# A change to a kernel

A Trainium2 kernel in Tile. Each change is traced through the code before it is run; then its result is given, and at the end why.

## The inputs

From the reference program:

~~~python
D_MODEL = 2048
BATCH = 1
SEQ = 256
DEPTH = 1
N_FOX_HEADS = 8
FOX_HEAD_DIM = D_MODEL // 16
FOX_WIDTH = N_FOX_HEADS * FOX_HEAD_DIM
N_MLSTM_HEADS = 4
MLSTM_V_DIM = D_MODEL // 8
MLSTM_QK_DIM = MLSTM_V_DIM // 2
MLSTM_WIDTH = N_MLSTM_HEADS * MLSTM_V_DIM
MLSTM_QK_WIDTH = N_MLSTM_HEADS * MLSTM_QK_DIM
MIX_WIDTH = FOX_WIDTH + MLSTM_WIDTH
CONV_WIDTH = 4
D_FF = ((8 * D_MODEL // 3 + 255) // 256) * 256
Q_BLOCK = 128
MLSTM_CHUNK = 64
N_ADA = 9
ALPHA = (2 * DEPTH) ** 0.25
BETA = (8 * DEPTH) ** -0.25
LN_EPS = 1e-5
COL_FOX_Q = 0
COL_FOX_K = COL_FOX_Q + FOX_WIDTH
COL_FOX_V = COL_FOX_K + FOX_WIDTH
COL_FOX_F = COL_FOX_V + FOX_WIDTH
COL_MLSTM_Q = COL_FOX_F + N_FOX_HEADS
COL_MLSTM_K = COL_MLSTM_Q + MLSTM_QK_WIDTH
COL_MLSTM_V = COL_MLSTM_K + MLSTM_QK_WIDTH
COL_MLSTM_I = COL_MLSTM_V + MLSTM_WIDTH
COL_MLSTM_F = COL_MLSTM_I + N_MLSTM_HEADS
COL_MLSTM_O = COL_MLSTM_F + N_MLSTM_HEADS
IN_WIDTH = COL_MLSTM_O + MLSTM_WIDTH
_drawn_inputs = setup_inputs
def setup_inputs(seed: int = 0) -> dict:
    key = jax.random.key(seed)
    ks = jax.random.split(key, 24)
    f32 = jnp.float32
    def nrm(k, shape, s):
        return jax.random.normal(k, shape, f32) * s
    D = D_MODEL
    return {
        'x': nrm(ks[0], (BATCH, SEQ, D), 1.0),
        'c': nrm(ks[1], (BATCH, D), 1.0),
        'w_ada': nrm(ks[2], (DEPTH, D, N_ADA * D), 0.1 * D ** -0.5),
        'b_ada': nrm(ks[3], (DEPTH, N_ADA * D), 0.01),
        'ffn1_w_in': nrm(ks[4], (DEPTH, D, 2 * D_FF), D ** -0.5),
        'ffn1_w_out': nrm(ks[5], (DEPTH, D_FF, D), BETA * D_FF ** -0.5),
        'ln1_g': 1.0 + nrm(ks[6], (DEPTH, D), 0.05),
        'ln1_b': nrm(ks[7], (DEPTH, D), 0.02),
        'w_in': nrm(ks[8], (DEPTH, D, IN_WIDTH), D ** -0.5),
        'fox_f_bias': jnp.linspace(1.0, 6.0, N_FOX_HEADS, dtype=f32)[None, :] + nrm(ks[9], (DEPTH, N_FOX_HEADS), 0.1),
        'mlstm_conv_w': nrm(ks[10], (DEPTH, CONV_WIDTH, 2 * MLSTM_QK_WIDTH), CONV_WIDTH ** -0.5),
        'mlstm_conv_b': nrm(ks[11], (DEPTH, 2 * MLSTM_QK_WIDTH), 0.02),
        'mlstm_i_bias': nrm(ks[12], (DEPTH, N_MLSTM_HEADS), 0.1),
        'mlstm_f_bias': jnp.linspace(3.0, 6.0, N_MLSTM_HEADS, dtype=f32)[None, :] + nrm(ks[13], (DEPTH, N_MLSTM_HEADS), 0.1),
        'mlstm_norm_g': 1.0 + nrm(ks[14], (DEPTH, MLSTM_WIDTH), 0.05),
        'w_out': nrm(ks[15], (DEPTH, MIX_WIDTH, D), BETA * MIX_WIDTH ** -0.5),
        'ln2_g': 1.0 + nrm(ks[16], (DEPTH, D), 0.05),
        'ln2_b': nrm(ks[17], (DEPTH, D), 0.02),
        'ffn2_w_in': nrm(ks[18], (DEPTH, D, 2 * D_FF), D ** -0.5),
        'ffn2_w_out': nrm(ks[19], (DEPTH, D_FF, D), BETA * D_FF ** -0.5),
        'ln3_g': 1.0 + nrm(ks[20], (DEPTH, D), 0.05),
        'ln3_b': nrm(ks[21], (DEPTH, D), 0.02),
    }
def setup_inputs(seed=0):
    import zlib
    import numpy as np
    out = dict(_drawn_inputs(seed))
    spreads = {}
    factors = {'b_ada': 5.098,
     'mlstm_conv_b': 7.331,
     'mlstm_i_bias': 200.0,
     'mlstm_norm_g': 6.076,
     'ln2_b': 2.802,
     'ln3_b': 2.772}
    for name, (base, spread) in spreads.items():
        noise = np.random.default_rng([zlib.crc32(name.encode()), seed]).standard_normal(out[name].shape)
        drawn = base * np.exp(spread * noise) if base else spread * noise
        out[name] = __import__('jax').numpy.asarray(drawn.astype(out[name].dtype))
    for name, factor in factors.items():
        out[name] = (out[name] * factor).astype(out[name].dtype)
    return out
~~~

## The kernel

This version passes the check below. Parts that the changes do not touch are left out, as marked.

~~~python
from contextlib import ExitStack, contextmanager
import concourse.bass as bass
import concourse.tile as tile
from concourse import mybir
from concourse._compat import with_exitstack
F32 = mybir.dt.float32
F32R = mybir.dt.float32r
AF = mybir.ActivationFunctionType
ALU = mybir.AluOpType
AX = mybir.AxisListType
PSUM = bass.MemoryType.PSUM
P = 128
T = 256
D = 2048
KD = D // P
DFF = 5632
KF = DFF // P
ALPHA = 2.0 ** 0.25
EPS = 1e-5
NFH = 8
NMH = 4
MV = 256
C_FQ, C_FK, C_FV = 0, 1024, 2048
C_MQ, C_MK, C_MV, C_MO = 3080, 3592, 4104, 5136
QK_SCALE = 128.0 ** -0.5
NEG = -1.0e30
# ... lines 27 to 34 left out
):
    nc = tc.nc
    V, S, G_, PE, SP = nc.vector, nc.scalar, nc.gpsimd, nc.tensor, nc.sync
    cst = ctx.enter_context(tc.tile_pool(name="cst", bufs=1))
    wp = ctx.enter_context(tc.tile_pool(name="wp", bufs=1))
    def gap(pool, nbytes, name):
        pool.tile([P, nbytes // 4], F32, tag=name, name=name)
    wp.tile([P, 4, 520], F32, tag="raw", bufs=3, name="raw_place")
    gap(wp, 320, "gap_hi")
    wp.tile([P, 1024], F32R, tag="hi", bufs=6, name="hi_place")
    wp.tile([P, 10], F32, tag="sums", bufs=4, name="sums_place")
    wp.tile([P, 2, 3], F32, tag="nm", bufs=4, name="nm_place")
    wp.tile([P, 1024], F32R, tag="lo", bufs=6, name="lo_place")
    ap = ctx.enter_context(tc.tile_pool(name="ap", bufs=1))
    sm = ctx.enter_context(tc.tile_pool(name="sm", bufs=2))
    pm = ctx.enter_context(tc.tile_pool(name="pm", bufs=5, space=PSUM))
    pa = ctx.enter_context(tc.tile_pool(name="pa", bufs=3, space=PSUM))
    def mm_tile(name):
        return pm.tile([P, 512], F32, tag="mm", name=name)
    def aux_tile(name):
        return pa.tile([P, 512], F32, tag="aux", name=name)
    ident = cst.tile([P, P], F32, name="ident")
# ... lines 57 to 59 left out
    tri = ap.tile([P, 2 * P], F32, tag="ahi", name="tri")
# ... lines 61 to 63 left out
    trir = cst.tile([P, 2 * P], F32R, name="trir")
# ... lines 65 to 67 left out
    crow = ap.tile([KD, P], F32, tag="alo", name="crow")
    SP.dma_start(crow, c[0].rearrange("(k p) -> k p", p=P))
    res = cst.tile([P, 2, D], F32, name="res")
    for a in range(2):
        SP.dma_start(res[:, a, :], x[0, a * P:(a + 1) * P, :])
    csil = cst.tile([P, KD], F32, name="csil")
# ... lines 74 to 76 left out
    bcol = cst.tile([P, 9, KD], F32, name="bcol")
    mhalf = cst.tile([P, 8], F32, name="mhalf")
    G_.memset(mhalf, -0.5)
    def load_bcol():
        brow = ap.tile([72, 2, P], F32, tag="ahi", name="brow")
        SP.dma_start(brow, b_ada[0].rearrange("(h r p) -> r h p", h=2, p=P))
        bps = aux_tile("bps")
        for i in range(2):
            PE.transpose(bps[:, i * 72:(i + 1) * 72], brow[:, i, :], ident[:72, :72])
        V.tensor_copy(bcol.rearrange("p v k -> p (v k)"), bps[:, :144])
        for v in (1, 4, 7):
            V.tensor_scalar_add(bcol[:, v, :], bcol[:, v, :], 1.0)
    gbias = cst.tile([P, 16], F32, name="gbias")
    hcol = cst.tile([P, 8, 6], F32, name="hcol")
    def load_mixer_smalls():
        hrow = ap.tile([6, 1024], F32, tag="acc", name="hrow")
# ... lines 93 to 106 left out
    def pinned():
        with ExitStack() as s:
            for i in pin.values():
                s.enter_context(tc.issue_after(i))
            yield
    def split(src, hi, lo):
        S.copy(hi, src)
        return V.tensor_tensor(out=lo, in0=src, in1=hi.bitcast(F32), op=ALU.subtract)
    scsh = cst.tile([P, 9, KD], F32, name="scsh")
    gate = cst.tile([P, D], F32, name="gate")
    def pair_cols(v, j):
        return w_ada[0, :, v * D:(v + 2) * D].rearrange("k (v n) -> k v n", v=2)[:, :, j * 512:(j + 1) * 512]
    def ada_acc(acc, raw, k):
        if k == 0:
            V.tensor_scalar_mul(acc, raw, csil[:, k:k + 1])
        else:
            V.scalar_tensor_tensor(out=acc, in0=raw, scalar=csil[:, k:k + 1], in1=acc,
                                   op0=ALU.mult, op1=ALU.add)
    def ada_split(acc, tag):
        ahi = ap.tile([P, 512], F32R, tag="ahi", name=f"ahi{tag}")
        alo = ap.tile([P, 512], F32R, tag="alo", name=f"alo{tag}")
        split(acc, ahi, alo)
        return ahi, alo
    def ada_sum(parts, tag):
        bc = aux_tile(f"bc{tag}")
        for i in range(2):
            PE.matmul(bc, onesr, parts[i], start=i == 0, stop=i == 1)
        return bc
    def ada_pair(v, js):
        for j in js:
            src = pair_cols(v, j)
            acc = ap.tile([P, 2, 512], F32, tag="acc", name=f"acc{v}_{j}")
            for k in range(KD):
                raw = ap.tile([P, 2, 512], F32, tag="araw", bufs=2, name=f"ar{v}_{j}_{k}")
# ... lines 141 to 143 left out
            for i in range(2):
# ... lines 145 to 148 left out
                dg = ap.tile([P, 4, P], F32, tag="alo", name=f"dg{v}_{j}_{i}")
# ... lines 150 to 154 left out
    def ada_gate(v, s):
        for j in range(2):
            c0 = v * D + j * 1024
            acc = ap.tile([P, 1024], F32, tag="acc", name=f"acc{v}_{j}")
            for k in range(KD):
                raw = ap.tile([P, 1024], F32, tag="araw", bufs=2, name=f"ar{v}_{j}_{k}")
# ... lines 161 to 175 left out
    PAUSE = 1
    def ada_queue(*parts):
        def gen():
            for p in parts:
                yield from p
                parts_done[0] += 1
                yield PAUSE
        ada_left["g"] = gen()
    parts_done = [0]
    owed = [0]
    def pump(n):
        owed[0] += n
        while owed[0] >= 1:
            with pinned():
                got = next(ada_left["g"], 0)
            if got is PAUSE:
                break
            owed[0] -= 1
    def need(n):
        while parts_done[0] < n and next(ada_left["g"], 0) != 0:
            owed[0] = 0
    def rsqrt(dst, vv):
        n = vv.shape[-1]
        gap(sm, n * 4, f"rq{n}")
        G_.tensor_tensor(out=dst, in0=vv, in1=mhalf[:, :n], op=ALU.pow)
    def together(*gens):
        gens = list(gens)
        while gens:
            gens = [g for g in gens if next(g, 0) is None]
    def row_std(mv, rs, st):
        V.bn_aggr(mv, st)
        yield
        V.tensor_scalar_add(mv[:, 1:2], mv[:, 1:2], EPS)
        yield
        rsqrt(rs, mv[:, 1:2])
        yield
    def small(n, tag, name):
        return (wp if tag == "sums" else sm).tile([P, n], F32, tag=tag, bufs=4, name=name)
    def stat_tile(tag):
        return sm.tile([P, 4, 6], F32, tag="st", bufs=6, name=f"st_{tag}")
    seq = [0]
    def ntag():
        seq[0] += 1
        return str(seq[0])
    def modulate_both(v, j, rs, xT):
        xf = npool.tile([P, 4, T], F32, tag="xf", name=f"xf{ntag()}")
# ... lines 222 to 242 left out
    def modulate_tile(v, a, k0, nk, rs, xT, xs=None, on_v=False):
        ts_ = slice(a * P, (a + 1) * P)
        n = npool.tile([P, nk * P], F32, tag="n", bufs=2, name=f"n_{ntag()}")
# ... lines 246 to 255 left out
        xf = npool.tile([P, nk, P], F32, tag="xf" if xs is None else "xe", bufs=2 if xs is None else 6,
# ... lines 257 to 268 left out
        hi, lo = (x[:, k0:k0 + nk, ts_] for x in xT)
        S.copy(hi, xf)
        yield
        yield V.tensor_tensor(out=lo, in0=xf, in1=hi.bitcast(F32), op=ALU.subtract)
    def new_xT(tag):
        return (xp.tile([P, KD, T], F32R, name=f"xhi_{tag}"), xp.tile([P, KD, T], F32R, name=f"xlo_{tag}"))
    def load_w(src, nk, w, name, by_parts=False, behind=None, into=None):
        raw = wp.tile([P, nk, w], F32, tag="raw", bufs=3, name=f"raw_{name}")
# ... lines 277 to 280 left out
        for q in range(nk // h):
# ... lines 282 to 293 left out
            hi = wp.tile([P, h, w], F32R, tag="hi", bufs=6, name=f"hi_{name}{q}")
            lo = wp.tile([P, h, w], F32R, tag="lo", bufs=6, name=f"lo_{name}{q}")
# ... lines 296 to 301 left out
    def mm3(o, ah, al, bh, bl, start, stop):
        PE.matmul(o, ah, bh, start=start, stop=False)
        PE.matmul(o, ah, bl, start=False, stop=False)
        PE.matmul(o, al, bh, start=False, stop=stop)
    def cols_form_a(src, c0, outs, xT, name, npump, halves=(0, 1)):
        xhi, xlo = xT
        for kh in halves:
            for k8, hi, lo in load_w(src[kh * 1024:(kh + 1) * 1024, c0:c0 + 256], 8, 256, f"{name}_{kh}"):
                k = kh * 8 + k8
                for f in range(2):
                    fs = slice(f * P, (f + 1) * P)
                    mm3(outs[f], hi[:, fs], lo[:, fs], xhi[:, k, :], xlo[:, k, :],
                        k == 8 * halves[0], k == 8 * halves[-1] + 7)
            npump()
    def ffn_in(w, xT, hT, j0, tag, npump):
        for j in range(j0, DFF // 256):
            ps = [mm_tile(f"gu_{tag}{j}_{f}") for f in range(2)]
            for gu in range(2):
                last = gu and j == DFF // 256 - 1
                cols_form_a(w, gu * DFF + j * 256, [p[:, gu * T:(gu + 1) * T] for p in ps], xT,
                            f"{tag}i{j}_{gu}", (lambda: None) if last else npump)
            for f in range(2):
                sg = sm.tile([P, T], F32, tag="sg", bufs=2, name=f"sg_{tag}{j}_{f}")
                S.activation(sg, ps[f][:, :T], AF.Silu)
                pin["h"] = V.tensor_tensor(out=hT[:, 2 * j + f, :], in0=sg, in1=ps[f][:, T:], op=ALU.mult).ins
        for _ in range(2):
            npump()
    def out_proj(w, rows, nk, tag, npump, finish, before=None, turned=False, spare=None):
        st = [stat_tile(f"{tag}{a}") for a in range(2)]
        nheld = 4 if spare else 3
        col = 0
        late = []
        def catch_up(n):
            while n and late:
                if next(late[0], 0) == 0:
                    late.pop(0)
                else:
                    n -= 1
        for width in (1024, 512, 512):
            nb, kn = width // 512, 2048 // width
            nu = nk // kn
            us = list(range(nu))
            if turned:
                us = us[nu // 2:] + us[nu // 4:nu // 2] + us[:nu // 4]
            ps = {(a, b): mm_tile(f"o_{tag}{col}{a}{b}") for b in range(nb) for a in range(2)}
            lastg = col + width == D
            held = []
            def products(a, args):
                ts_ = slice(a * P, (a + 1) * P)
                for k, hh, hl, hi, lo in args:
                    for b in range(nb):
                        mm3(ps[a, b], hh[:, ts_], hl[:, ts_], hi[:, b * 512:(b + 1) * 512],
                            lo[:, b * 512:(b + 1) * 512], k == us[0] * kn, k == us[-1] * kn + kn - 1)
            def add_up(a, ps=ps, col=col, bs=range(nb)):
                for b in bs:
                    cs = slice(col + b * 512, col + (b + 1) * 512)
                    r = res[:, a, cs]
                    V.tensor_tensor(out=ps[a, b], in0=ps[a, b], in1=gate[:, cs], op=ALU.mult)
                    yield
                    V.scalar_tensor_tensor(out=r, in0=r, scalar=ALPHA, in1=ps[a, b],
                                           op0=ALU.mult, op1=ALU.add)
                    yield
                    V.bn_stats(st[a][:, col // 512 + b, :], r)
                    yield
# ... lines 366 to 389 left out
            if lastg:
                catch_up(99)
                finish(lambda a: products(a, held), add_up, st)
            else:
                col += width
    def ln_params(g, b, tag):
        lg = lnp.tile([P, D], F32, tag="lg", name=f"lg_{tag}")
        lb = lnp.tile([P, D], F32, tag="lb", name=f"lb_{tag}")
        SP.dma_start(lg, g.to_broadcast([P, D]))
        SP.dma_start(lb, b.to_broadcast([P, D]))
        return lg, lb
# ... lines 401 to 440 left out
    def boundary(add_up, st, lgb, v, tag, xT, entry, nk, raws):
# ... lines 442 to 446 left out
        def w_hi():
            k = len(ws)
            hi = wp.tile([P, 1024], F32R, tag="hi", bufs=6, name=f"hi_{tag}e{k}")
            S.copy(hi, raws[k // 2][:, k % 2, :])
            ws.append((k, hi, wp.tile([P, 1024], F32R, tag="lo", bufs=6, name=f"lo_{tag}e{k}")))
        def w_lo(k):
            V.tensor_tensor(out=ws[k][2], in0=raws[k // 2][:, k % 2, :], in1=ws[k][1].bitcast(F32), op=ALU.subtract)
# ... lines 454 to 526 left out
            def first(a, j):
                r = res[:, a, j * 1024:(j + 1) * 1024]
                V.scalar_tensor_tensor(out=r, in0=r, scalar=mv[a][:, 0:1], in1=lgb[0][:, j * 1024:(j + 1) * 1024],
                                       op0=ALU.subtract, op1=ALU.mult)
            def second(a, c0, c1):
                r = res[:, a, c0:c1]
                V.scalar_tensor_tensor(out=r, in0=r, scalar=rs[a], in1=lgb[1][:, c0:c1], op0=ALU.mult, op1=ALU.add)
                SP.dma_start(out[0, a * P:(a + 1) * P, c0:c1], r)
# ... lines 535 to 547 left out
        def split_products(a, k, hi, lo, start, stop):
            ts_ = slice(a * P, (a + 1) * P)
            for b in range(2):
                bs = slice(b * 512, (b + 1) * 512)
                mm3(ps[a, b], xT[0][:, k, ts_], xT[1][:, k, ts_], hi[:, bs], lo[:, bs], start, stop)
# ... lines 553 to 566 left out
    def entry_of(load, got, u0, u1):
        for u in range(u0, u1):
            got[u] = []
            for item in load(u):
                got[u].append(item)
                yield
    R_F, R_IN, R_OUT, R_MX, R_A, R_B = 1.25, 1.2, 1, 1.42, 1.05, .6
    NP = 2
    right = dict(side="right")
    def at(rate):
        return lambda: pump(rate)
    NE = 24
    class Rows:
        def __init__(self, early, late):
            self.parts = early, late
        def __getitem__(self, key):
            p, f, t = key
            a, b = (f.start, f.stop) if isinstance(f, slice) else (f, f + 1)
            assert b <= NE or a >= NE
            r = self.parts[a >= NE][p, a % NE if a < NE else a - NE:b if b <= NE else b - NE, t]
            return r if isinstance(f, slice) else r[:, 0, :]
    hp = tc.alloc_tile_pool(name="hp1", bufs=1)
    h_late = hp.tile([P, KF - NE, T], F32, name="hT1b")
    h0 = [hp.tile([P, 2, T], F32R, name=f"h0_{i}") for i in range(2)]
    hp_early = tc.alloc_tile_pool(name="hp1e", bufs=1)
    hT = Rows(hp_early.tile([P, NE, T], F32, name="hT1a"), h_late)
    ep = tc.alloc_tile_pool(name="ep1", bufs=1)
    xp = tc.alloc_tile_pool(name="xp1", bufs=1, **right)
    npool = tc.alloc_tile_pool(name="np1", bufs=1, **right)
    xT = new_xT("f1")
    W1 = ffn1_w_in[0]
    def first_columns(j, acc, mb, ws, shifts=None):
        cps = aux_tile(f"cp{j}"), mm_tile(f"cq{j}")
        def column(q):
            cp = cps[q % 2][:, q:q + 2]
            qs = slice(q * P, (q + 1) * P)
            for v in range(2):
                if shifts is None:
                    PE.matmul(cp[:, v:v + 1], acc[:, v, qs], ones[:, 0:1], start=True, stop=True)
                elif v:
                    PE.matmul(cp[:, 1:2], acc[:, qs], ones[:, 0:1], start=True, stop=True)
                else:
                    PE.matmul(cp[:, 0:1], shifts[:, qs], ones[0:1, 0:1], start=True, stop=True)
            k = 4 * j + q
            V.tensor_tensor(out=scsh[:, 0:2, k:k + 1], in0=cp.unsqueeze(2), in1=bcol[:, 0:2, k:k + 1], op=ALU.add)
# ... lines 612 to 623 left out
    def first_ada0(ws):
        src = pair_cols(0, 0)
        acc = gate[:, :512]
        part = mm_tile("row0")
        shifts = ap.tile([P, 2, 512], F32, tag="acc", name="shifts")[0:1, 0, :]
        spots = [hT[:, 4 * i:4 * i + 4, :].rearrange("p f t -> p (f t)") for i in range(KF // 4)] + [gate[:, 1024:]]
        spots = [r.rearrange("p (v n) -> p v n", v=2) for r in spots]
        for k in range(KD):
            if k in (12, 13):
                raw = ap.tile([P, 2, 512], F32, tag="araw", bufs=2, name=f"ar0_0_{k}")
            elif k == 14:
                next(ws)
                raw = ep.tile([P, 2, 512], F32, tag="aw", name=f"ar0_0_{k}")
# ... lines 637 to 654 left out
    def first_ada(j):
        src = pair_cols(0, j)
        if j % 2:
            acc = ap.tile([P, 2, 512], F32, tag="acc", name=f"acc0_{j}")
        else:
            acc = gate[:, :1024].rearrange("p (v n) -> p v n", v=2)
        for k in range(KD):
            where, tag, n = (ep, "aw", 1) if k % 3 == 2 else (ap, "araw", 2)
            raw = where.tile([P, 2, 512], F32, tag=tag, bufs=n, name=f"ar0_{j}_{k}")
# ... lines 664 to 677 left out
    NS = 12
    def first_part(f0, f1):
        if f0 < KF:
            return hT[:, f0:f1, :]
        return gate[:, 1024 + (f0 - KF) * T:1024 + (f1 - KF) * T].rearrange("p (f t) -> p f t", t=T)
    def first_w(j, i):
        c0 = (i % 2) * DFF + i // 2 * 512
        for k, hi, lo in load_w(W1[j * 512:(j + 1) * 512, c0:c0 + 512], 4, 512, f"s{j}_{i}",
                                not i + j):
            yield 4 * j + k, hi, lo
    def first_in(j, i, ws):
# ... lines 689 to 697 left out
        for b, ps in enumerate(pss):
# ... lines 699 to 704 left out
            if j == 3 and gu:
                for f in range(f0, f0 + 2):
                    sg = sm.tile([P, T], F32, tag="sg", bufs=2, name=f"sgs{f}")
# ... lines 708 to 710 left out
    def ws_halves():
        it = first_w(0, 0)
        for _ in range(2):
            ws.extend(next(it) for _ in range(2))
            yield
# ... lines 716 to 739 left out
                    s.enter_context(tc.issue_after(x_cast[0]))
                    s.enter_context(tc.issue_after(pin["x"]))
                first_in(j, i, ws if i + j == 0 else first_w(j, i))
            for _ in range((2, 1, 2, 1, 2, 2, 1, 2, 1, 2, 1, 0)[i] if j < 3 else i not in (4, 9, 11)):
                with pinned():
                    next(fa, 0)
            if j == 3 and i > 2:
                pump(R_F)
    npool.release()
    ep.release()
    ffn_in(W1, xT, hT, NS, "f1", at(R_IN))
    xp.release()
    lnp = tc.alloc_tile_pool(name="ln1", bufs=1, **right)
    lgb = ln_params(ln1_g, ln1_b, "1")
    for t in ("hhi", "hlo"):
        lnp.tile([P, 2, T], F32R, tag=t, bufs=6, name=f"{t}_place")
    gap(lnp, 320, "gap_h")
    need(1)
    W = w_in[0]
    def mo_raw(u):
        raw = wp.tile([P, 2, 1024], F32, tag="raw", bufs=3, name=f"raw_mo{u}")
        SP.dma_start(raw, W[u * 256:(u + 1) * 256, C_MO:C_MO + 1024].rearrange("(k p) n -> p k n", p=P))
        return raw
    def mo_load(u):
        for k, hi, lo in load_w(W[u * 256:(u + 1) * 256, C_MO:C_MO + 1024], 2, 1024, f"mo_{u}", u == 3):
            yield 2 * u + k, hi, lo
    ent = {}
    def finish1(products, add_up, st):
        need(2)
        products(0)
        products(1)
        ent["dead"].release()
        hp.release()
        ent["xp"] = tc.alloc_tile_pool(name="xp2", bufs=1)
        gap(ent["xp"], 544, "gap_x")
        ent["np"] = tc.alloc_tile_pool(name="np2", bufs=1)
        ent["f"] = (add_up, st)
    def h_rows(k):
        if first:
            hhi, hlo = first.pop()
        else:
            hhi = lnp.tile([P, 2, T], F32R, tag="hhi", bufs=6, name=f"hh{ntag()}")
            hlo = lnp.tile([P, 2, T], F32R, tag="hlo", bufs=6, name=f"hl{ntag()}")
        split(hT[:, k:k + 2, :], hhi, hlo)
        return [(hhi[:, q, :], hlo[:, q, :]) for q in range(2)]
    first = [h0]
    def dead_rows():
        hp_early.release()
        ent["dead"] = dp = tc.alloc_tile_pool(name="dead", bufs=1)
        his, los = ([dp.tile([P, 2, 512], F32R, name=f"d{x}{q}") for q in range(2)] for x in ("hi", "lo"))
        for i in range(2):
            first.append([dp.tile([P, 2, T], F32R, name=f"d{x}{i}") for x in ("hh", "hl")])
        return [(his[q], [los[q]]) for q in range(2)]
    out_proj(ffn1_w_out[0], h_rows, KF, "f1", at(R_OUT), finish1, spare=dead_rows)
    xp, npool = ent["xp"], ent["np"]
    xT = new_xT("mx")
    raws = [mo_raw(u) for u in range(3)]
    mow = {}
    fence, _, xs, ws = boundary(*ent["f"], lgb, 3, "1", xT, entry_of(mo_load, mow, 3, 6), KD, raws)
    lnp.release()
    def sigmoid_table():
        q = sm.tile([P, 1], F32, tag="rq1", name="rq_table")
        tc.keep_in_program_order(S.activation(q, mhalf[:, :1], AF.Sigmoid))
    mps = {(a, b): mm_tile(f"mo{a}{b}") for a in range(2) for b in range(2)}
    with tc.issue_after(fence.ins):
        cols_1024(raws, xs, ws, mow, mo_load, mps, xT, at(R_MX), 0, 8, sigmoid_table)
    npool.release()
    xhi, xlo = xT
    mx = tc.alloc_tile_pool(name="mx", bufs=1, **right)
    yF = mx.tile([P, NFH, T], F32, tag="yF", name="yF")
    def m_tile(name, dt=F32):
        return mx.tile([P, 2, MV + 2], dt, tag="m", bufs=9, name=name)
    yM = [m_tile(f"yM{h}") for h in range(NMH)]
    og = [m_tile(f"og{h}") for h in range(NMH)]
    mask2 = mx.tile([P, 2 * P], F32, name="mask2")
    G_.memset(mask2, 0.0)
    G_.affine_select(out=mask2[:, P:], in_=mask2[:, P:], compare_op=ALU.is_ge, fill=NEG, base=0,
                     pattern=[[-1, P]], channel_multiplier=1)
    side = []
    done = set()
    def advance(n):
        for g in list(side):
            if n == 0:
                break
            got = next(g, 0)
            if got == 0:
                side.remove(g)
            n -= got is not True
    def until(names):
        while not done.issuperset(names):
            advance(NP)
    def step():
        pump(R_MX)
        advance(NP)
    def wait(names):
        while not done.issuperset(names):
            yield True
    emptied = [None]
    def cols_form_b(c0, col, ws, use, name):
        ps = {(a, b): mm_tile(f"b_{name}{col}{a}{b}") for b in range(len(ws)) for a in range(2)}
        cb = [sum(ws[:b]) for b in range(len(ws) + 1)]
        for u in range(4):
            for k4, hi, lo in load_w(W[u * 512:(u + 1) * 512, c0 + col:c0 + col + cb[-1]], 4, cb[-1],
                                     f"{name}{col}_{u}", behind=emptied[0] if u else None):
                k = u * 4 + k4
                for a in range(2):
                    ts_ = slice(a * P, (a + 1) * P)
                    for b in range(len(ws)):
                        bs = slice(cb[b], cb[b + 1])
                        mm3(ps[a, b][:, :ws[b]], xhi[:, k, ts_], xlo[:, k, ts_], hi[:, bs], lo[:, bs],
                            k == 0, k == KD - 1)
            step()
        for b in range(len(ws)):
            for a in range(2):
                emptied[0] = use(col + cb[b], a, ps[a, b], ws[b]).ins
    def log_sigmoid(dst, src):
        ab = sm.tile([P, 2, 12], F32, tag="ab", bufs=1, name="ab")
        V.scalar_tensor_tensor(out=ab, in0=src, scalar=-1.0, in1=src, op0=ALU.mult, op1=ALU.max)
        S.activation(ab, ab, AF.Exp, scale=-1.0)
        S.activation(ab, ab, AF.Ln, bias=1.0)
        V.tensor_scalar_min(dst, src, 0.0)
        V.tensor_tensor(out=dst, in0=dst, in1=ab, op=ALU.subtract)
    def cumsum_col(dst, lf, n, tag):
        ps = aux_tile(f"cc_{tag}")
        PE.matmul(ps[:, 0:n], triu1[:, :P], lf[:, 0, :], start=True, stop=True)
        PE.matmul(ps[:, n:2 * n], ones, lf[:, 0, :], start=True, stop=False)
        PE.matmul(ps[:, n:2 * n], triu1[:, :P], lf[:, 1, :], start=False, stop=True)
        V.tensor_copy(dst, ps[:, :2 * n].rearrange("p (a n) -> p a n", a=2))
    def form_a_four(c0, name, before_last=lambda: None):
        ps = [mm_tile(f"pr_{name}{i}") for i in range(2)]
        for u in range(4):
            if u == 3:
                before_last()
            for k4, hi, lo in load_w(W[u * 512:(u + 1) * 512, c0:c0 + 512], 4, 512, f"{name}{u}"):
                k = 4 * u + k4
                for f in range(4):
                    fs = slice(f * P, (f + 1) * P)
                    mm3(ps[f // 2][:, f % 2 * T:(f % 2 + 1) * T], hi[:, fs], lo[:, fs], xhi[:, k, :], xlo[:, k, :],
                        k + f % 2 == 0, k + f % 2 == KD)
            step()
        return [ps[f // 2][:, f % 2 * T:(f % 2 + 1) * T] for f in range(4)]
    gz = mx.tile([P, 2, 16], F32, name="gz")
    def use_fv(col, a, ps, w):
        wv = min(w, 1024 - col)
        out_ = S.copy(yF[:, col // P:(col + wv) // P, a * P:(a + 1) * P],
                      ps[:, :wv].rearrange("p (h n) -> p h n", n=P))
        if wv < w:
            out_ = S.copy(gz[:, a, 0:8], ps[:, wv:w])
            V.tensor_tensor(out=gz[:, a, 0:8], in0=gz[:, a, 0:8], in1=gbias[:, 0:8], op=ALU.add)
        return out_
    lg = mx.tile([P, 2, 12], F32, name="lg")
    ccol = mx.tile([P, 2, 12], F32, name="ccol")
    fcol, mcol = ccol[:, :, 0:8], ccol[:, :, 8:12]
    LO = 32
    nfrow = mx.tile([P, T], F32R, name="nfrow")
    ng = mx.tile([P, T], F32R, name="ng")
    lg2 = mx.tile([P, 2, LO + 8], F32, name="lg2")
    acol = mx.tile([P, 2, LO + 4], F32, name="acol")
    for t in (nfrow.bitcast(F32), ng.bitcast(F32), lg2, acol):
        G_.memset(t, 0.0)
    rowsel = mx.tile([P, 8], F32R, name="rowsel")
    V.tensor_tensor(out=rowsel, in0=ident[:, :8], in1=ident[:, LO:LO + 8], op=ALU.add)
    def sel(h):
        return rowsel[:, h:h + 1].to_broadcast([P, P])
    def fox_head(qs, h):
        yield from wait(["gates"])
        lps = aux_tile(f"lps{h}")
        s = mx.tile([P, 3 * P], F32, tag="s", bufs=2, name=f"s{h}")
        nm = wp.tile([P, 2, 3], F32, tag="nm", bufs=4, name=f"nm{h}")
        for qt in range(2):
            cs = slice(qt * P, P + qt * T)
            nk = P * (qt + 1)
            PE.matmul(lps[:, cs], qs[:, 0, qt * P:(qt + 1) * P], qs[:, 1, :nk], start=True, stop=False)
            PE.matmul(lps[:, cs], sel(h), nfrow[:, :nk], start=False, stop=True)
        cols = [slice(0, P), slice(P, 3 * P)]
        with tc.manual_schedule(engines={mybir.EngineType.DVE}):
            for qt, cs in enumerate(cols):
                V.scalar_tensor_tensor(out=s[:, cs], in0=lps[:, cs], scalar=fcol[:, qt, h:h + 1],
                                       in1=mask2[:, T - P * (qt + 1):], op0=ALU.add, op1=ALU.add)
            for qt, cs in enumerate(cols):
                V.tensor_reduce(out=nm[:, qt, 0:1], in_=s[:, cs], axis=AX.X, op=ALU.max, negate=True)
        for qt, cs in enumerate(cols):
            S.activation(s[:, cs], s[:, cs], AF.Exp, bias=nm[:, qt, 0:1], accum_out=nm[:, qt, 1:2])
        for qt, cs in enumerate(cols):
            V.reciprocal(nm[:, qt, 2:3], nm[:, qt, 1:2])
            S.mul(s[:, cs], s[:, cs], nm[:, qt, 2:3])
        done.add(f"qs{h}")
        yield
        tps = aux_tile(f"ptp{h}")
        for i in range(3):
            PE.transpose(tps[:, i * P:(i + 1) * P], s[:, i * P:(i + 1) * P], ident)
        if h in (2, 3):
            pT = mx.tile([P, 2, T + 4], F32, tag="u", bufs=2, name=f"pT{h}").rearrange("p a t -> p (a t)")
        else:
            pT = mx.tile([P, 3 * P], F32, tag="pT", bufs=2, name=f"pT{h}")
        S.copy(pT[:, :3 * P], tps[:, :3 * P])
        yield
        if h < 4:
            yield from wait(["fv0"])
        yps = aux_tile(f"yps{h}")
        PE.matmul(yps[:, :T], yF[:, h, :P], pT[:, :T], start=True, stop=False)
        PE.matmul(yps[:, P:T], yF[:, h, P:], pT[:, T:3 * P], start=False, stop=True)
        S.copy(yF[:, h, :], yps[:, :T])
        done.add(f"row{h}")
        yield
    for h in range(NMH):
        V.memset(yM[h][:, :, MV:], 1.0)
    def use_mv(col, a, ps, w):
        wv = min(w, 1024 - col)
        for i in range(0, wv, MV):
            out_ = S.copy(yM[(col + i) // MV][:, a, :MV], ps[:, i:i + MV])
        if wv < w:
            S.copy(gz[:, a, 12:16], ps[:, wv:wv + 4])
            out_ = S.copy(gz[:, a, 8:12], ps[:, wv + 4:w])
            V.tensor_tensor(out=gz[:, a, 8:12], in0=gz[:, a, 8:12], in1=gbias[:, 12:16], op=ALU.add)
            V.tensor_tensor(out=gz[:, a, 12:16], in0=gz[:, a, 12:16], in1=gbias[:, 8:12], op=ALU.add)
        return out_
    nacol = mx.tile([P, 2, 4], F32, name="nacol")
    em = mx.tile([P, 2, 4], F32, name="em")
    gp = [mx.tile([LO + 4, P + T], F32, name=f"gp{i}") for i in range(2)]
    def gates():
        log_sigmoid(lg, gz[:, :, 0:12])
        yield
        cumsum_col(ccol, lg, 12, "g")
        for i in (0, LO):
            V.tensor_copy(lg2[:, :, i:i + 8], lg[:, :, 0:8])
        ps = aux_tile("frow")
        PE.matmul(ps[:LO + 8, :T], lg2[:, 0, :], triu1, start=True, stop=False)
        PE.matmul(ps[:LO + 8, P:T], lg2[:, 1, :], triu1[:, :P], start=False, stop=True)
        S.mul(nfrow[:LO + 8], ps[:LO + 8, :T], -1.0)
        low = nfrow[LO:LO + 8]
        V.scalar_tensor_tensor(out=low, in0=ps[LO:LO + 8, :T], scalar=-1.0, in1=low.bitcast(F32),
                               op0=ALU.mult, op1=ALU.subtract)
        for i in (0, LO):
            V.tensor_tensor(out=acol[:, :, i:i + 4], in0=gz[:, :, 12:16], in1=mcol, op=ALU.subtract)
        V.tensor_scalar_mul(nacol, acol[:, :, 0:4], -1.0)
        yield
        aps = aux_tile("aps")
        for a in range(2):
            PE.transpose(aps[:LO + 4, a * P:(a + 1) * P], acol[:, a, :], ident)
        for i in range(2):
            V.memset(gp[i][:, :P], 0.0)
        V.tensor_scalar_max(gp[0][:, P:], aps[:LO + 4, :T], 0.0)
        for i in range(8):
            sh = 1 << i
            V.tensor_tensor(out=gp[(i + 1) % 2][:, P:], in0=gp[i % 2][:, P:],
                            in1=gp[i % 2][:, P - sh:P + T - sh], op=ALU.max)
        S.copy(ng[:LO + 4], gp[0][:, P:])
        low = ng[LO:LO + 4]
        V.tensor_tensor(out=low, in0=gp[0][LO:, P:], in1=low.bitcast(F32), op=ALU.subtract)
        for _ in range(4):
            yield
        gps = aux_tile("gps")
        for a in range(2):
            PE.transpose(gps[:, a * 4:(a + 1) * 4], gp[0][:4, P + a * P:P + (a + 1) * P], ident[:4, :4])
        V.tensor_tensor(out=em, in0=mcol, in1=gps[:, :8].rearrange("p (a n) -> p a n", a=2), op=ALU.add)
        S.activation(em, em, AF.Exp, scale=-1.0)
        done.add("gates")
        yield
    def conv_part(us, os_, i):
        for h, o in enumerate(os_):
            hc = hcol[:, 4 * i + h, :]
            u, y = us[h // 2][:, h % 2, :], o[:, i, :]
            S.activation(y, u[:, 4:4 + T], AF.Identity, bias=hc[:, 4:5], scale=hc[:, 3:4])
            for jj in range(3):
                V.scalar_tensor_tensor(out=y, in0=u[:, 1 + jj:1 + jj + T], scalar=hc[:, jj:jj + 1], in1=y,
                                       op0=ALU.mult, op1=ALU.add)
            if h % 2:
                yield
        for o in os_:
            S.activation(o[:, i, :], o[:, i, :], AF.Silu)
            if i:
                S.mul(o[:, 1, :], o[:, 1, :], QK_SCALE)
        if i:
            q = sm.tile([P, 1], F32, tag="rq1", name="rq_exp")
            S.activation(q, os_[3][:, 1, 0:1], AF.Exp, scale=0.0)
        done.add(f"conv{i}")
        yield
    ss = mx.tile([P, 2, NMH], F32, name="ss")
    def hm(h):
        return yM[h][:, :, :MV]
    def mlstm_head(o, h):
        yield from wait(["gates", "conv1"])
        qm, km = o[:, 0, :], o[:, 1, :]
        gb = aux_tile(f"gb{h}")
        sps = [aux_tile(f"sps{h}")[:, :T], gb[:, T:T + P]]
        dm = mx.tile([P, T + P], F32, tag="dm", bufs=2, name=f"dm{h}")
        PE.matmul(gb[:, :T], sel(h), ng, start=True, stop=True)
        for i in range(2):
            PE.matmul(sps[i], km[:, i * P:(i + 1) * P], qm[:, i * P:], start=True, stop=True)
        for i in range(2):
            d = dm[:, i * T:T + i * P]
            S.activation(d, gb[:, i * P:T], AF.Relu, bias=nacol[:, i, h:h + 1])
            S.activation(d, d, AF.Exp, scale=-1.0)
            V.tensor_tensor(out=d[:, :P], in0=d[:, :P], in1=triu1[:, :P], op=ALU.mult)
            V.tensor_tensor(out=d, in0=sps[i], in1=d, op=ALU.mult)
        done.add(f"o{h}")
        yield
        yield True
        nps = [aux_tile(f"nps{h}{tt}") for tt in range(2)]
        for tt in range(2):
            PE.matmul(nps[tt][:, :MV + 1], dm[:, tt * P:(tt + 1) * P], yM[h][:, 0, :MV + 1],
                      start=True, stop=tt == 0)
        PE.matmul(nps[1][:, :MV + 1], dm[:, T:], yM[h][:, 1, :MV + 1], start=False, stop=True)
        for tt in range(2):
            dn = sm.tile([P, 2], F32, tag="dn", bufs=4, name=f"dn{h}{tt}")
            V.scalar_tensor_tensor(out=dn[:, 0:1], in0=nps[tt][:, MV:MV + 1], scalar=-1.0, in1=em[:, tt, h:h + 1],
                                   op0=ALU.mult, op1=ALU.max)
            V.tensor_tensor(out=dn[:, 0:1], in0=nps[tt][:, MV:MV + 1], in1=dn[:, 0:1], op=ALU.max)
            V.reciprocal(dn[:, 1:2], dn[:, 0:1])
            S.mul(hm(h)[:, tt, :], nps[tt][:, :MV], dn[:, 1:2])
            S.activation(nps[tt][:, :MV], hm(h)[:, tt, :], AF.Square, accum_out=ss[:, tt, h:h + 1])
        done.add(f"head{h}")
        yield
    rr = mx.tile([P, 8], F32, name="rr")
    def mlstm_rms():
        yield from wait([f"head{h}" for h in range(NMH)])
        V.tensor_scalar(out=ss, in0=ss, scalar1=1.0 / MV, scalar2=EPS, op0=ALU.mult, op1=ALU.add)
        rsqrt(rr, ss.rearrange("p a n -> p (a n)"))
        done.add("rms")
        yield
    m_parts = {}
    def mlstm_out(h):
        yield from wait(["rms"])
        for tt in range(2):
            o = og[h][:, tt, :MV]
            V.scalar_tensor_tensor(out=o, in0=hm(h)[:, tt, :], scalar=rr[:, tt * 4 + h:tt * 4 + h + 1],
                                   in1=o, op0=ALU.mult, op1=ALU.mult)
        yield
        yp = aux_tile(f"ytp{h}")
        for tt in range(2):
            for b in range(2):
                PE.transpose(yp[:, b * T + tt * P:b * T + (tt + 1) * P],
                             og[h][:, tt, b * P:(b + 1) * P], ident)
        his, los = (m_tile(f"y{i}_{h}", F32R) for i in "hl")
        for b in range(2):
            hi, lo = m_parts[h, b] = his[:, b, :MV], los[:, b, :MV]
            y, g = yp[:, b * T:(b + 1) * T], hcol[:, 2 * h + b, 5:6]
            S.activation(hi, y, AF.Copy, scale=g)
            V.scalar_tensor_tensor(out=lo, in0=y, scalar=g, in1=hi.bitcast(F32), op0=ALU.mult, op1=ALU.subtract)
            done.add(f"row{8 + 2 * h + b}")
        yield
    for a in range(2):
        for h in range(NMH):
            emptied[0] = S.activation(og[h][:, a, :MV], mps[a, h // 2][:, h % 2 * MV:(h % 2 + 1) * MV],
                                      AF.Sigmoid).ins
    cols_form_b(C_FV, 512, [256, 264], use_fv, "fv")
    cols_form_b(C_MV, 512, [256, 264], use_mv, "mv")
    side.append(gates())
    cols_form_b(C_MV, 0, [512], use_mv, "mv")
    def new_qk(name, before):
        until(before)
        return mx.tile([P, 2, T], F32, tag="qk", bufs=4, name=name)
    def fox_heads(h0, name, before):
        qs = {}
        def queries():
            for h in range(h0, h0 + 4):
                qs[h] = new_qk(f"qs{h}", before(h))
                S.mul(qs[h][:, 0, :], psq[h - h0], QK_SCALE)
        psq = form_a_four(C_FQ + h0 * P, f"f{name}")
        psk = form_a_four(C_FK + h0 * P, f"f{name}k", queries)
        for h in range(h0, h0 + 4):
            S.copy(qs[h][:, 1, :], psk[h - h0])
            side.append(fox_head(qs[h], h))
    fox_heads(4, "b", lambda h: ())
    for i, c0 in enumerate((C_MQ, C_MK)):
        ps = form_a_four(c0, f"m{i}")
        if i:
            until(["conv0"])
        us = [mx.tile([P, 2, T + 4], F32, tag="u", bufs=2, name=f"u_{i}_{h}") for h in range(2)]
        for u in us:
            V.memset(u[:, :, 0:4], 0.0)
        for h in range(NMH):
            S.copy(us[h // 2][:, h % 2, 4:], ps[h])
        if i == 0:
            os_ = [new_qk(f"o_{h}", [f"qs{h + 4}"]) for h in range(NMH)]
        side.append(conv_part(us, os_, i))
    side += [mlstm_head(o, h) for h, o in enumerate(os_)]
    side.append(mlstm_rms())
    side += [mlstm_out(h) for h in range(NMH)]
    fox_heads(0, "a", lambda h: [f"o{h}"])
    cols_form_b(C_FV, 0, [512], use_fv, "fv")
    done.add("fv0")
    xp.release()
    lnp = tc.alloc_tile_pool(name="ln2", bufs=1)
    lgb = ln_params(ln2_g, ln2_b, "2")
    def before(k):
        until([f"row{i}" for i in (k, k + 1)])
        if k == 2:
            need(4)
    gap(lnp, 224, "gap_y")
    yhi, ylo = (lnp.tile([P, NFH, T], F32R, name=f"y{i}") for i in ("hi", "lo"))
    def y_rows(k):
        if k >= 8:
            return [m_parts[(k - 8) // 2, b] for b in range(2)]
        hi, lo = yhi[:, k:k + 2, :], ylo[:, k:k + 2, :]
        if f"parts{k}" not in done:
            split(yF[:, k:k + 2, :], hi, lo)
            done.add(f"parts{k}")
        return [(hi[:, q, :], lo[:, q, :]) for q in range(2)]
    W2 = ffn2_w_in[0]
    def gu_raw(u):
        raw = wp.tile([P, 2, 2, 512], F32, tag="raw", bufs=3, name=f"raw_gu{u}")
        src = W2[u * 256:(u + 1) * 256, :].rearrange("k (g n) -> k g n", g=2)[:, :, :512]
        for k in range(2):
            SP.dma_start(raw[:, k], src[k * P:(k + 1) * P])
        return raw.rearrange("p k g n -> p k (g n)")
    def gu_load(u):
        raw = gu_raw(u)
        for k in range(2):
            hi = wp.tile([P, 1024], F32R, tag="hi", bufs=6, name=f"hi_gu{u}{k}")
            lo = wp.tile([P, 1024], F32R, tag="lo", bufs=6, name=f"lo_gu{u}{k}")
            for b in range(2):
                bs = slice(b * 512, (b + 1) * 512)
                split(raw[:, k, bs], hi[:, bs], lo[:, bs])
            yield 2 * u + k, hi, lo
    def finish2(products, add_up, st):
        products(0)
        products(1)
        mx.release()
        ent["xp"] = tc.alloc_tile_pool(name="xp3", bufs=1, **right)
        ent["np"] = tc.alloc_tile_pool(name="np3", bufs=1, **right)
        ent["f"] = (add_up, st)
    def dead_heads():
        hi = mx.tile([P, 2, 2, 512], F32R, tag="yF", name="yw")
        lo = [mx.tile([P, 1, 512], F32R, tag="qk", bufs=4, name=f"yw{k}") for k in range(4)]
        return [(hi[:, q], lo[2 * q:2 * q + 2]) for q in range(2)]
    out_proj(w_out[0], y_rows, KD, "mx", step, finish2, before, True, dead_heads)
    xp, npool = ent["xp"], ent["np"]
    xT = new_xT("f2")
    raws = [gu_raw(u) for u in range(3)]
    guw = {}
    fence, mr2, xs, ws = boundary(*ent["f"], lgb, 6, "2", xT, entry_of(gu_load, guw, 3, 4), 8, raws)
    lnp.release()
    gups = {(a, g): mm_tile(f"ge{g}{a}") for a in range(2) for g in range(2)}
    with tc.issue_after(fence.ins):
        cols_1024(raws, xs, ws, guw, gu_load, gups, xT, at(R_A), 0, 4)
    npool.release()
    hp = tc.alloc_tile_pool(name="hp2", bufs=1)
    hT = hp.tile([P, KF, T], F32, name="hT2")
    first.append([hp.tile([P, 2, T], F32R, name=f"h1_{i}") for i in range(2)])
    npool = tc.alloc_tile_pool(name="np4", bufs=1, **right)
    def part(a, g):
        i = 36 + 4 * a + 2 * g
        return hT[:, i:i + 2, :].rearrange("p f t -> p (f t)")
    for a in range(2):
        for g in range(2):
            S.copy(part(a, g), gups[a, g])
    def half_in(j, kh, tag):
        ps = [mm_tile(f"{tag}{j}_{f}") for f in range(2)]
        for gu in range(2):
            cols_form_a(W2, gu * DFF + j * 256, [p[:, gu * T:(gu + 1) * T] for p in ps], xT,
                        f"{tag}{j}_{gu}", at(R_B if kh else R_A), (kh,))
        return ps
    def late_features(i, n):
        need(n)
        mb = modulate_both(6, i, mr2, xT)
        next(mb)
        return mb
    for j in range(2, 10):
        if j == 8:
            for _ in mb:
                pass
        if j == 7:
            mb = late_features(2, 5)
        ps = half_in(j, 0, "fh")
        for f in range(2):
            i = 2 * j + f
            S.copy(hT[:, i, :], ps[f][:, :T])
            S.copy(hT[:, i + 16, :], ps[f][:, T:])
    mb = late_features(3, 6)
    gups = {(a, g): mm_tile(f"gf{g}{a}") for a in range(2) for g in range(2)}
    cols_1024([], {}, [], {}, gu_load, gups, xT, at(R_B), 4, 8, lambda: [None for _ in mb])
    for a in range(2):
        for g in range(2):
            V.tensor_tensor(out=part(a, g), in0=part(a, g), in1=gups[a, g], op=ALU.add)
        S.activation(part(a, 0), part(a, 0), AF.Silu)
        V.tensor_tensor(out=part(a, 0), in0=part(a, 0), in1=part(a, 1), op=ALU.mult)
    for j in range(2, 10):
        ps = half_in(j, 1, "fs")
        if j == 2:
            for a in range(2):
                tp = aux_tile(f"tpe{a}")
                for q in range(4):
                    PE.transpose(tp[:, q * P:(q + 1) * P], part(a, 0)[:, q * P:(q + 1) * P], ident)
                S.copy(hT[:, 0:4, a * P:(a + 1) * P], tp.rearrange("p (k t) -> p k t", k=4))
        for f in range(2):
            i = 2 * j + f
            g, u = hT[:, i, :], hT[:, i + 16, :]
            V.tensor_tensor(out=g, in0=g, in1=ps[f][:, :T], op=ALU.add)
            V.tensor_tensor(out=u, in0=u, in1=ps[f][:, T:], op=ALU.add)
            sg = sm.tile([P, T], F32, tag="sg", bufs=2, name=f"sgf{i}")
            S.activation(sg, g, AF.Silu)
            V.tensor_tensor(out=g, in0=sg, in1=u, op=ALU.mult)
    npool.release()
    ffn_in(W2, xT, hT, 10, "f2", at(R_B))
    need(7)
    xp.release()
    lnp = tc.alloc_tile_pool(name="ln3", bufs=1, **right)
    lgb = ln_params(ln3_g, ln3_b, "3")
    for t in ("hhi", "hlo"):
        lnp.tile([P, 2, T], F32R, tag=t, bufs=6, name=f"{t}_place")
    gap(lnp, 320, "gap_h")
    def finish3(products, add_up, st):
        to_out(products, add_up, st, lgb)
    out_proj(ffn2_w_out[0], h_rows, KF, "f2", at(R_B), finish3)
    hp.release()
    lnp.release()
_INS = ['x', 'c', 'w_ada', 'b_ada', 'ffn1_w_in', 'ffn1_w_out', 'ln1_g', 'ln1_b', 'w_in', 'fox_f_bias',
        'mlstm_conv_w', 'mlstm_conv_b', 'mlstm_i_bias', 'mlstm_f_bias', 'mlstm_norm_g', 'w_out',
        'ln2_g', 'ln2_b', 'ffn2_w_in', 'ffn2_w_out', 'ln3_g', 'ln3_b']
_OUTS = [((1, 256, 2048), 'float32')]
def kernel(**inputs):
    import numpy as _np
    import concourse.bacc as _bacc
    import concourse.tile as _tile
    from concourse import mybir as _mybir
    from concourse.bass_utils import run_bass_kernel_spmd as _run
    nc = _bacc.Bacc("TRN2", target_bir_lowering=False, num_devices=1)
    arrays, args = {}, []
    for name in _INS:
        a = _np.ascontiguousarray(inputs[name])
        arrays[f"in_{name}_dram"] = a
        args.append(nc.dram_tensor(f"in_{name}_dram", a.shape, _mybir.dt.from_np(a.dtype), kind="ExternalInput").ap())
    for i, (shape, dtype) in enumerate(_OUTS):
        dt = _mybir.dt.from_np(_np.dtype(dtype))
        args.append(nc.dram_tensor(f"out_{i}_dram", shape, dt, kind="ExternalOutput").ap())
    with _tile.TileContext(nc) as tc:
        layer_kernel(tc, *args)
    r = _run(nc, [arrays], core_ids=[0])
    return r.results[0]["out_0_dram"]
~~~

## The check

Each version is built for the chip and then run in the instruction-level simulator with its race detector on. The run must end, and the outputs must be finite and agree with the reference within bounds. A version can fail by a data race, a semaphore race, a deadlock, NaN or inf, wrong values, a read of memory that it has not written, or a refusal by the build. The simulator fills memory that was never written with NaN and refuses most reads of bytes that still belong to an earlier tile. Tile gives a tile its slot at its first write; tiles of one tag take their slots in the order in which the code first writes them, while other ready work may be reordered; a deadlock over slots is found when the kernel is built.

## Change 1, to the kernel above

~~~diff
--- before.py
+++ after.py
@@ -901,10 +901,13 @@
     V.tensor_tensor(out=rowsel, in0=ident[:, :8], in1=ident[:, LO:LO + 8], op=ALU.add)
     def sel(h):
         return rowsel[:, h:h + 1].to_broadcast([P, P])
+    def earlier(h, n):
+        n = (h - 4) % 8 - n
+        return [(n + 4) % 8] if n >= 0 else []
     def fox_head(qs, h):
-        yield from wait(["gates"])
+        yield from wait(["gates"] + [f"turned{e}" for e in earlier(h, 3)])
         lps = aux_tile(f"lps{h}")
-        s = mx.tile([P, 3 * P], F32, tag="s", bufs=2, name=f"s{h}")
+        s = mx.tile([P, 3 * P], F32, tag="s", bufs=3, name=f"s{h}")
         nm = wp.tile([P, 2, 3], F32, tag="nm", bufs=4, name=f"nm{h}")
         for qt in range(2):
             cs = slice(qt * P, P + qt * T)
@@ -925,6 +928,7 @@
             S.mul(s[:, cs], s[:, cs], nm[:, qt, 2:3])
         done.add(f"qs{h}")
         yield
+        yield from wait([f"row{e}" for e in earlier(h, 2)])
         tps = aux_tile(f"ptp{h}")
         for i in range(3):
             PE.transpose(tps[:, i * P:(i + 1) * P], s[:, i * P:(i + 1) * P], ident)
@@ -933,6 +937,7 @@
         else:
             pT = mx.tile([P, 3 * P], F32, tag="pT", bufs=2, name=f"pT{h}")
         S.copy(pT[:, :3 * P], tps[:, :3 * P])
+        done.add(f"turned{h}")
         yield
         if h < 4:
             yield from wait(["fv0"])
@@ -1101,7 +1106,6 @@
         for h in range(h0, h0 + 4):
             S.copy(qs[h][:, 1, :], psk[h - h0])
             side.append(fox_head(qs[h], h))
-    fox_heads(4, "b", lambda h: ())
     for i, c0 in enumerate((C_MQ, C_MK)):
         ps = form_a_four(c0, f"m{i}")
         if i:
@@ -1112,12 +1116,14 @@
         for h in range(NMH):
             S.copy(us[h // 2][:, h % 2, 4:], ps[h])
         if i == 0:
-            os_ = [new_qk(f"o_{h}", [f"qs{h + 4}"]) for h in range(NMH)]
+            os_ = [new_qk(f"o_{h}", ()) for h in range(NMH)]
         side.append(conv_part(us, os_, i))
     side += [mlstm_head(o, h) for h, o in enumerate(os_)]
     side.append(mlstm_rms())
     side += [mlstm_out(h) for h in range(NMH)]
-    fox_heads(0, "a", lambda h: [f"o{h}"])
+    NP = 3
+    fox_heads(4, "b", lambda h: [f"o{h - 4}"])
+    fox_heads(0, "a", lambda h: [f"qs{h + 4}"])
     cols_form_b(C_FV, 0, [512], use_fv, "fv")
     done.add("fv0")
     xp.release()
~~~

### Trace

1. The diff, hunk by hunk.
 - Hunk 1 adds `earlier(h, n)`. `fox_head` now also waits on `turned{e}`, and tag "s" in `mx` goes from 2 to 3 slots of [P, 384] F32 (1536 B more per partition).
 - Hunk 2 adds a wait on `row{e}` before the `ptp` aux tile.
 - Hunk 3 adds `done.add(f"turned{h}")` after the pT copy.
 - Hunk 4 removes `fox_heads(4, "b", ...)` ahead of the MQ/MK loop.
 - Hunk 5 drops the `qs` waits for `os_`, sets `NP = 3`, and calls `fox_heads(4)` then `fox_heads(0)` after the mLSTM generators are queued. Their "qk" slots wait on `o{h-4}` and `qs{h+4}`. The tags reached indirectly are "dm" (2 slots) and "aux" (3 PSUM banks).

2. `earlier`, evaluated by hand. The index (h-4)%8 maps 4,5,6,7,0,1,2,3 to 0..7. With n=3, heads 4,5,6 get [], head 7 gets [4], head 0 gets [5], head 3 gets [0]. With n=2, head 6 gets [4], 7 gets [5], 0 gets [6], 2 gets [0]. Every name refers to a head queued earlier in `side`. Heads 2 and 3 wait for rows 0 and 1, which need `fv0`. That name is added after the last `cols_form_b`, and the later `until` in `before` drives them on. No cycle among generator names appears here.

3. "s" slots. With three, head 7 writes its `s` only after `turned4`, which is added once the transposes reading s4 have been emitted. So the first write of the fourth tile follows the code of the first tile's last reads. The stagger matches the slot count.

4. "qk" slots. o_0..o_3 take four slots, and qs4 needs o_0 released. `done.add(f"o{h}")` follows the score matmuls, the last reads of qm and km, so `until(["o0"])` puts those reads in the code before qs4's write. For qs0, `qs4` is added after the `lps` matmuls. This closes.

5. `NP = 3` binds the local that the closures `until` and `step` read, so steps run before that line use 2 and later ones 3. `advance(n)` makes one pass over `list(side)`, decrements n for every result that is not True, and stops at 0. The question is whether the mLSTM heads still interleave in a way that "dm" with two slots and "aux" with three can serve.

6. Baseline pace, for comparison. At the old `fox_heads(0)`, `side` held conv0 (only its end left), conv1, heads 0..3, and so on, with NP=2.
 - Pass 1: conv0 end, conv1 part 1. Pass 2: conv1 part 2, the rest wait.
 - Pass 3: conv1 done, head 0 stage 1. Pass 4: conv1 end, head 0 `yield True`, head 1 stage 1.
 - Pass 5: head 0 runs its `nps` stage, head 1 True, head 2 stage 1.
 So the code held head 0's reads of dm0 before head 2's first write of dm2. That is what served the two slots.

7. The new pace up to the heads. `gates` has seven yields plus an end, which is eight calls. It is queued before `cols_form_b(C_MV, 0, [512], ...)`, whose four `step()` calls make four; the four of `form_a_four(C_MQ)` make the other four, so gates ends there. conv0 is appended. It yields at h=1, at h=3 and after Silu, then ends: four calls, exactly the four steps of `form_a_four(C_MK)`. `until(["conv0"])` runs nothing. When `NP = 3` is set, `side` is [conv1, head 0, 1, 2, 3, rms, out 0..3].

8. The passes in `psq` of `fox_heads(4)`, with n=3.
 - Pass 1: conv1 part 1; every other generator returns True.
 - Pass 2: conv1 part 2; the same.
 - Pass 3: conv1 adds "conv1" (n=2), head 0 stage 1 (n=1), head 1 stage 1 (n=0).
 - Pass 4: conv1 ends (n=2), head 0 `yield True`, head 1 `yield True`, head 2 stage 1 (n=1), head 3 stage 1 (n=0).
 In `psk`, pass 5 is the first in which head 0 and head 1 emit their `nps` matmuls. Both names in `wait(["gates", "conv1"])` are present from pass 3, so no head is held back.

9. The code order of first writes follows. Tag "aux" from these heads: gb0, sps0, gb1, sps1, gb2, sps2, gb3, sps3, nps00, nps01, and so on. Tag "dm": dm0, dm1, dm2, dm3.

10. Slots by hand. gb0 and sps0 are read into dm0 and freed, and gb1 and sps1 into dm1 likewise. Both "dm" slots are now held, since dm0 and dm1 are still to be read by `PE.matmul(nps[tt][:, :MV + 1], dm[:, tt * P:(tt + 1) * P], ...)` and `PE.matmul(nps[1]..., dm[:, T:], ...)`. Next gb2 and sps2 take two aux slots. Their readers are `S.activation(d, gb[:, i * P:T], AF.Relu, ...)`, which writes dm2, and `V.tensor_tensor(out=d, in0=sps[i], in1=d, ...)`. dm2 has no slot until dm0 is released, so gb2 and sps2 stay held.

11. Could other ready work free dm0? The scheduler may move ready instructions past the blocked activation, but dm0 is released only after the matmuls into nps00 and nps01. Those tiles carry tag "aux" and come after gb3 and sps3 in first-write order. gb3 takes the third aux slot. It cannot be freed either, because its readers write dm3, which comes behind dm2. sps3 finds no slot, and nps00 stands behind it. The cycle is complete: dm2 waits for dm0's release, that for nps00, that for sps3's slot, that for gb2, sps2 or gb3, and those for dm2 or dm3.

12. Could aux tiles of other code help? Any ada or projection use of tag "aux" only adds tiles to the same ordered queue, and `form_a_four` uses "mm". The left-out lines of the ada generators cannot move nps00 ahead of sps3. PE's own order is no rescue, since the missing thing is a slot.

13. Remaining places. The extra 1536 B sits in `mx`; part of the pool layout is left out, so its total cannot be formed. The operands are unchanged in kind. Every `until` ends in Python: o0..o3 are all added by pass 4, and qs4..7 follow from the fox stages. So tracing completes and the stall falls to slot allocation.

14. Weighing. The slot cycle of steps 8 to 11 holds on every schedule that respects the first-write order of a tag, and it is found when the kernel is built. Lack of space is only a remote possibility. The renamed waits and the third "s" slot look sound. The failure comes from the new pace: two heads start in pass 4 before either earlier head drains its `dm`. The forecast is a deadlock over slots.

Verdict before the run: it deadlocks (chance of passing: 5 in 100).

### Result

The version deadlocked.

~~~text
DeadlockException: Deadlock detected!
Tile sps3_10459 (needed by I-10462, InstMatmult from kernel.py::1034) is waiting for a slot of tag 'aux' of pool 'pa' (bufs=3); all of that tag's slots are held by gb2_10444, gb3_10458, sps2_10445.
Tile dm2_10446 (needed by I-10450, InstActivation from kernel.py::1037) is waiting for a slot of tag 'dm' of pool 'mx' (bufs=2); all of that tag's slots are held by dm0_10332, dm1_10346.
Tile qs7_10737 (needed by I-10738, InstActivation from kernel.py::1103) is waiting for a slot of tag 'qk' of pool 'mx' (bufs=4); all of that tag's slots are held by o_3_9835, qs4_10731, qs5_10733, qs6_10735.
Tile ahi5_0_1_11094 (needed by I-11096, InstTensorCopy from kernel.py::113) is waiting for a slot of tag 'ahi' of pool 'ap' (bufs=1); all of that tag's slots are held by ahi5_0_0_10945.
Tile ar5_1_2_11290 (needed by I-11291, InstDMACopy from kernel.py::161) is waiting for a slot of tag 'araw' of pool 'ap' (bufs=2); all of that tag's slots are held by ar5_1_0_11284, ar5_1_1_11287.
Tile acc5_1_11283 (needed by I-11286, InstTensorScalarPtr from kernel.py::121) is waiting for a slot of tag 'acc' of pool 'ap' (bufs=1); all of that tag's slots are held by acc5_0_10416.
Tile pr_fak1_11150 (needed by I-11163, InstMatmult from kernel.py::303) is waiting for a slot of tag 'mm' of pool 'pm' (bufs=5); all of that tag's slots are held by pr_fa0_10806, pr_fa1_10807, pr_fak0_11149, pr_fb1_10112, pr_fbk1_10473.
Tile hi_fak30_11434 (needed by I-11436, InstTensorCopy from kernel.py::113) is waiting for a slot of tag 'hi' of pool 'wp' (bufs=6); all of that tag's slots are held by hi_fak00_11153, hi_fak01_11181, hi_fak10_11223, hi_fak11_11251, hi_fak20_11335, hi_fak21_11363.
Tile raw_fv0_2_11641 (needed by I-11642, InstDMACopy from kernel.py::279) is waiting for a slot of tag 'raw' of pool 'wp' (bufs=3); all of that tag's slots are held by raw_fak3_11432, raw_fv0_0_11508, raw_fv0_1_11589.
[cut]
~~~

## Trying a fix

Steps 10 and 11 found this fault: `sps3` lacks an `aux` slot beside `gb2`, `gb3` and `sps2`, while `dm2` waits behind `dm0` and `dm1`. `NP = 3` starts heads 2 and 3 too early; each must follow the drain two heads back.

~~~diff
--- before.py
+++ after.py
@@ -1025,5 +1025,5 @@
         return yM[h][:, :, :MV]
     def mlstm_head(o, h):
-        yield from wait(["gates", "conv1"])
+        yield from wait(["gates", "conv1"] + [f"head{e}" for e in range(h - 1)])
         qm, km = o[:, 0, :], o[:, 1, :]
         gb = aux_tile(f"gb{h}")
~~~

Head 2 now starts after `head0`, head 3 after `head0` and `head1`, so both `dm` reads precede each reuse in the code. Names point only backwards, so `until` on `o3` still ends. No bytes are added. The fox `s`, `pT` and `qk` reuses recount cleanly with three advances per pass. What remains is a fault the deadlock hid, in left-out lines. Chance of passing: 82 in 100.

The patched version passed the check.

The run confirms that the added waits end the deadlock, and that the third "s" slot fits and the new queueing holds; it was not run on a chip. The patch cures the fault for the check and gives up the fourth-pass start of heads 2 and 3. "each must follow the drain two heads back" is too strong: four "dm" slots would also break the cycle, if their bytes fit. `head0` for head 3 is redundant, since head 0 stands before head 1 in `side` and always adds its name first.

## Why change 1 failed

The deciding rule comes in part with the check: tiles of one tag are first written in code order; to this is added that a slot returns only after its tile's last use. Before the change, `NP = 2` let only one head start in each of passes three to five, so head 0's `nps` stage stood in the code before head 2's start, and two "dm" slots were enough.

On a chip. The build stops while the instructions are being ordered, so no program exists and nothing reaches a chip.

The trace in hindsight. Steps 8 to 11 decided the case and hold: the hand-run passes put the starts of heads 2 and 3 in pass four, and the predicted holders are those in the message. Step 12 rested partly on left-out ada lines; the listed holders of "aux", all from mLSTM heads, bear it out. The space question of step 13 is settled by the patched version, which differs only in one wait line. It likewise keeps the three "s" slots and the changed "qk" waits, so steps 2 to 4 have that pass behind them.

To carry over. When a change alters how many generators advance per pass or what is queued before them, replay the passes and list each tag's first writes. Where more tiles of a tag than it has slots are opened before the code that reads the oldest, check that no slot which that reader needs, its output tile's included, queues behind tiles that cannot be freed until the oldest is released. Extra tiles opened early cause no slot deadlock where no such cycle closes, whether by slots, by data or by any other ordering, such as a fixed engine order or a barrier.
